# A change to a kernel

A Trainium2 kernel in raw Bass for eight cores. Each change is traced through the code before it is run; then its result is given, and at the end why.

## The inputs

From the reference program:

~~~python
D_MODEL = 1024
BATCH = 8
SEQ = 2048
DEPTH = 1
EPS = 1e-6
PLE_DIM = 256
S5_GROUP_CH = 16
S5_GROUPS = D_MODEL // 32
S5_WIDTH = S5_GROUPS * S5_GROUP_CH
S5_STATE = 64
LRU_HEAD_DIM = 64
LRU_WIDTH = D_MODEL
LRU_HEADS = LRU_WIDTH // LRU_HEAD_DIM
LRU_C = 8.0
CONV_WIDTH = 4
FFN_HIDDEN = -(-8 * D_MODEL // (3 * 256)) * 256
IN_COLS = S5_WIDTH + LRU_WIDTH + 2 * D_MODEL
def setup_inputs(seed: int = 0) -> dict:
    key = jax.random.key(seed)
    ks = jax.random.split(key, 40)
    f32 = jnp.float32
    def nrm(k, shape, scale):
        return jax.random.normal(k, shape, f32) * scale
    def gain(k, shape):
        return 1.0 + 0.01 * jax.random.normal(k, shape, f32)
    G, N, P = S5_GROUPS, S5_STATE, S5_GROUP_CH
    lam_re = -0.5 + 0.01 * jax.random.normal(ks[3], (DEPTH, G, N), f32)
    lam_im = jnp.pi * jnp.arange(N, dtype=f32)[None, None, :] + 0.01 * jax.random.normal(ks[4], (DEPTH, G, N), f32)
    log_dt = jax.random.uniform(ks[5], (DEPTH, G), f32, math.log(1e-3), math.log(1e-1))
    u_a = jax.random.uniform(ks[16], (DEPTH, LRU_WIDTH), f32, 0.9, 0.999)
    a_base = u_a ** (1.0 / LRU_C)
    lru_lambda = jnp.log(a_base) - jnp.log1p(-a_base)
    return {
        "x": nrm(ks[0], (BATCH, SEQ, D_MODEL), 1.0),
        "p": nrm(ks[1], (DEPTH, BATCH, SEQ, PLE_DIM), 1.0),
        "g_mix": gain(ks[2], (DEPTH, D_MODEL)),
        "w_in": nrm(ks[6], (DEPTH, D_MODEL, IN_COLS), D_MODEL ** -0.5),
        "b_in": nrm(ks[7], (DEPTH, IN_COLS), 0.01),
        "lam_re": lam_re,
        "lam_im": lam_im,
        "log_dt": log_dt,
        "s5_b_re": nrm(ks[8], (DEPTH, G, N, P), (2 * P) ** -0.5),
        "s5_b_im": nrm(ks[9], (DEPTH, G, N, P), (2 * P) ** -0.5),
        "s5_c_re": nrm(ks[10], (DEPTH, G, P, N), N ** -0.5),
        "s5_c_im": nrm(ks[11], (DEPTH, G, P, N), N ** -0.5),
        "s5_d": nrm(ks[12], (DEPTH, G, P), 1.0),
        "w_glu": nrm(ks[13], (DEPTH, S5_WIDTH, S5_WIDTH), S5_WIDTH ** -0.5),
        "b_glu": nrm(ks[14], (DEPTH, S5_WIDTH), 0.01),
        "conv_w": nrm(ks[15], (DEPTH, CONV_WIDTH, LRU_WIDTH), CONV_WIDTH ** -0.5),
        "conv_b": nrm(ks[17], (DEPTH, LRU_WIDTH), 0.01),
        "w_r": nrm(ks[18], (DEPTH, LRU_HEADS, LRU_HEAD_DIM, LRU_HEAD_DIM), LRU_HEAD_DIM ** -0.5),
        "b_r": nrm(ks[19], (DEPTH, LRU_HEADS, LRU_HEAD_DIM), 0.01),
        "w_i": nrm(ks[20], (DEPTH, LRU_HEADS, LRU_HEAD_DIM, LRU_HEAD_DIM), LRU_HEAD_DIM ** -0.5),
        "b_i": nrm(ks[21], (DEPTH, LRU_HEADS, LRU_HEAD_DIM), 0.01),
        "lru_lambda": lru_lambda,
        "w_a_out": nrm(ks[22], (DEPTH, S5_WIDTH, D_MODEL), S5_WIDTH ** -0.5),
        "w_b_out": nrm(ks[23], (DEPTH, LRU_WIDTH, D_MODEL), LRU_WIDTH ** -0.5),
        "w_o": nrm(ks[24], (DEPTH, D_MODEL, D_MODEL), D_MODEL ** -0.5),
        "g_ffn": gain(ks[25], (DEPTH, D_MODEL)),
        "w_ffn_gate": nrm(ks[26], (DEPTH, D_MODEL, FFN_HIDDEN), D_MODEL ** -0.5),
        "w_ffn_up": nrm(ks[27], (DEPTH, D_MODEL, FFN_HIDDEN), D_MODEL ** -0.5),
        "w_ffn_down": nrm(ks[28], (DEPTH, FFN_HIDDEN, D_MODEL), FFN_HIDDEN ** -0.5),
        "g_ple_gate": gain(ks[29], (DEPTH, D_MODEL)),
        "w_ple_gate": nrm(ks[30], (DEPTH, D_MODEL, D_MODEL), D_MODEL ** -0.5),
        "b_ple_gate": nrm(ks[31], (DEPTH, D_MODEL), 0.01),
        "w_ple": nrm(ks[32], (DEPTH, PLE_DIM, D_MODEL), PLE_DIM ** -0.5),
        "g_ple": gain(ks[33], (DEPTH, D_MODEL)),
        "g_final": gain(ks[34], (D_MODEL,)),
    }
~~~

## The kernel

This version passes the check below. Parts that the changes do not touch are left out, as marked.

~~~python
import math
from contextlib import ExitStack
import numpy as np
import concourse.bass as bass
import concourse.mybir as mybir
from concourse.bass_utils import run_bass_kernel_spmd
F32 = mybir.dt.float32
BF16 = mybir.dt.bfloat16
I32 = mybir.dt.int32
AF = mybir.ActivationFunctionType
ALU = mybir.AluOpType
D = 1024
L = 2048
TB = 512
NB = L // TB
PLE = 256
S5W = 512
FFN = 2816
T8 = 8
NCH = TB // T8
NSLOT = 9
SLOT = 2048
NTAB = 81
EPS = 1e-6
TWO_PI = float(2 * math.pi)
PI = 3.1415925
SQRT2 = float(math.sqrt(2.0))
C_BIN, C_BGLU, C_CONVW, C_CONVB, C_BR, C_BI, C_LAM, NCOL = 0, 28, 32, 64, 72, 80, 88, 96
G_MIX, G_FFN, G_PLEG, G_PLE, G_FIN = range(5)
E_UA, E_UB, E_GA, E_PA, E_GB, E_PB, E_WO, E_FF, E_DN, E_PL, E_PG, NENT = 0, 2, 6, 10, 12, 16, 20, 24, 46, 58, 59, 63
def order():
    out = []
    def add(kind, b, i=0, j=0):
        out.append((kind, b, i, j))
    add("init", 0)
    for kind, i in (("xl", 0), ("xl", 1), ("xq", 0), ("xs", 0), ("xl", 2), ("xq", 1), ("xs", 1), ("xl", 3), ("xt", 0), ("xq", 2), ("xs", 2), ("xt", 1), ("xq", 3), ("xs", 3),
                    ("xt", 2), ("xt", 3), ("ub", 0), ("ub", 1), ("k1", 0), ("lc", 0), ("ri", 0), ("lc", 1), ("ri", 1), ("ub", 2), ("k2", 0), ("lt", 0), ("lt", 1), ("ub", 3), ("lg", 0),
                    ("lc", 2), ("ri", 2), ("lc", 3), ("ri", 3), ("le", 0), ("k3", 0), ("ub", 4), ("lt", 2), ("lt", 3), ("ub", 5), ("lg", 1), ("k4", 0), ("lc", 4), ("ri", 4), ("lc", 5), ("ri", 5),
                    ("le", 1), ("ua", 0), ("ua", 1), ("bi", 0), ("ua", 2), ("ua", 3), ("bi", 1), ("lt", 4), ("lt", 5), ("ub", 6), ("ub", 7), ("k5", 0), ("lg", 2),
                    ("lc", 6), ("ri", 6), ("lc", 7), ("ri", 7), ("le", 2), ("sxm", 0), ("sxa", 0), ("sxb", 0), ("lt", 6), ("lt", 7), ("lg", 3),
                    ("sxc", 0), ("sxd", 0), ("sxm", 1), ("le", 3), ("sym", 0), ("sya", 0), ("sya", 1), ("syb", 0), ("syb", 1), ("bo", 0),
# ... lines 42 to 48 left out
    for b in range(NB):
        n = b + 1
        at = {}
        def plan(blk, table):
            for slot, kinds in table:
                at.setdefault(slot, []).extend((kind, blk, i, 0) for kind, i in kinds)
        if n < NB and b == 0:
            plan(n, (("M0", (("xq", 0), ("xq", 1), ("xs", 0), ("xl", 2), ("xs", 1), ("xl", 3))), ("M1", (("xt", 0), ("xt", 1), ("xq", 2), ("xs", 2))), ("M2", (("xq", 3), ("xs", 3), ("xt", 2))),
                     ("M3", (("xt", 3), ("ua", 0), ("ua", 1), ("bi", 0))), ("M4", (("ua", 2), ("ua", 3), ("bi", 1))), ("M5", (("ub", 0), ("ub", 1), ("lc", 0))),
                     ("M6", (("lc", 1),)), ("M7", (("ub", 2), ("ub", 3), ("ri", 0))), ("W0", (("ri", 1), ("lg", 0))), ("W1", (("lt", 0), ("lt", 1))), ("W3", (("le", 0),)),
                     ("F3", (("sxm", 0), ("lc", 2))), ("F4", (("sxa", 0), ("lc", 3))), ("F5", (("ri", 2), ("ub", 4))), ("F6", (("ri", 3), ("lt", 2), ("lt", 3), ("sxb", 0))),
                     ("F7", (("lg", 1), ("ub", 5), ("lc", 4), ("sxc", 0))), ("F8", (("lc", 5), ("sxd", 0))), ("F9", (("sym", 0), ("le", 1), ("sya", 0))),
                     ("F10", (("sya", 1), ("syb", 0), ("syb", 1), ("ri", 4), ("ub", 6))), ("F11", (("ri", 5), ("lt", 4), ("lt", 5), ("bo", 0), ("ub", 7))),
                     ("F12", (("lg", 2), ("lc", 6))), ("F13", (("lc", 7), ("sxm", 1))), ("F14", (("le", 2), ("sxa", 1))), ("F15", (("ri", 6), ("sxb", 1))), ("F16", (("ri", 7), ("lt", 6), ("lt", 7))),
                     ("F17", (("lg", 3), ("sxc", 1))), ("F18", (("sxd", 1), ("sym", 1))), ("F19", (("le", 3),)), ("F20", (("sya", 2),)), ("F21", (("sya", 3), ("syb", 2), ("syb", 3))),
                     ("D0", (("bo", 1),))))
        elif n < NB:
            plan(n, (("M1", (("sxm", 0),)), ("M2", (("sxa", 0), ("ub", 0))), ("M3", (("sxb", 0), ("ub", 1))), ("M4", (("sxc", 0), ("lc", 0))), ("M5", (("sxd", 0), ("lc", 1))),
                     ("M6", (("sym", 0), ("sya", 0), ("sya", 1), ("syb", 0), ("syb", 1))), ("M7", (("ub", 2), ("ub", 3), ("ri", 0), ("bo", 0))),
                     ("W0", (("ri", 1), ("lg", 0))), ("W1", (("lt", 0), ("lt", 1))), ("W3", (("le", 0),)),
                     ("F3", (("lc", 2),)), ("F4", (("lc", 3),)), ("F5", (("ri", 2), ("ub", 4))), ("F6", (("ri", 3), ("lt", 2), ("lt", 3))),
                     ("F7", (("lg", 1), ("ub", 5), ("lc", 4))), ("F8", (("lc", 5),)), ("F9", (("le", 1), ("ub", 6))),
                     ("F10", (("ri", 4),)), ("F11", (("ri", 5), ("lt", 4), ("lt", 5), ("ub", 7), ("sxm", 1))), ("F12", (("lg", 2), ("lc", 6), ("sxa", 1))), ("F13", (("lc", 7),)), ("F14", (("le", 2),)),
                     ("F15", (("ri", 6), ("sxb", 1))), ("F16", (("ri", 7), ("lt", 6), ("lt", 7))), ("F17", (("lg", 3), ("sxc", 1))), ("F18", (("sxd", 1), ("sym", 1))),
                     ("F19", (("le", 3),)), ("F20", (("sya", 2),)), ("F21", (("sya", 3), ("syb", 2), ("syb", 3))), ("D0", (("bo", 1),))))
        if n < NB:
            plan(n, (("D4", (("glm", 0),)), ("D5", (("gle", 0), ("glm", 1), ("gle", 1))), ("D6", (("gle", 2), ("gle", 3)))))
        if b + 2 < NB:
            plan(b + 2, (("D0", (("xl", 0), ("xl", 1))), ("D4", (("xq", 0),)), ("D5", (("xq", 1), ("xs", 0), ("xl", 2))), ("D6", (("xs", 1), ("xl", 3), ("xt", 0))), ("D7", (("xt", 1),)),
                         ("D8", (("xq", 2),)), ("D9", (("xs", 2), ("xq", 3))), ("D10", (("xs", 3), ("ga", 0), ("xt", 2))), ("D11", (("xt", 3),)),
                         ("P1", (("ua", 0), ("ua", 1), ("bi", 0))), ("P2", (("ua", 2), ("ua", 3), ("bi", 1)))))
        def beside(slot):
            out.extend(at.get(slot, []))
# ... lines 82 to 117 left out
        for c in range(3, 22):
# ... lines 119 to 122 left out
        for h in range(2):
# ... lines 124 to 128 left out
            for tt in range(4):
# ... lines 130 to 133 left out
                elif tt == 0:
                    add("nq", b, 1, 0)
                    beside("D10")
                elif tt == 1:
                    add("nq", b, 1, 1)
                    add("pe", b, 0)
                    add("pq", b, 0)
                    add("ns", b, 1, 0)
                    beside("D11")
                elif tt == 2:
                    add("nq", b, 1, 2)
                    add("ns", b, 1, 1)
                    beside("D12")
                else:
                    add("nq", b, 1, 3)
        for kind, i in (("pa", 0), ("nt", 0), ("nt", 1), ("ns", 2), ("pg", 0), ("ns", 3), ("nt", 2), ("pe", 1), ("pq", 1), ("px", 0), ("pg", 1), ("gm", 0), ("pa", 1), ("fq", 0), ("nt", 3),
                        ("pf", 0), ("pe", 2), ("pq", 2), ("px", 1), ("pg", 2), ("pa", 2), ("fq", 1), ("pf", 1), ("pe", 3), ("pq", 3), ("px", 2), ("pg", 3), ("pa", 3), ("fq", 2), ("pf", 2), ("px", 3)):
# ... lines 151 to 179 left out
SCAN_RING = ("xT", "ua", "ub", "r", "i")
def bank_table(steps):
    at, had, user = {}, [0] * 8, [None] * 8
# ... lines 183 to 185 left out
        kind = g[0]
        if kind in SCAN_RING:
# ... lines 188 to 191 left out
        if kind in ("y", "gl"):
# ... lines 193 to 195 left out
        if kind in ("wo", "pg"):
# ... lines 197 to 201 left out
        if kind in ("fg", "fu"):
            return 2 + (2 * g[2]) % 6 + (kind == "fu"), 1
        if kind in ("G", "Tp"):
            return 4 + g[1] % 4, 1
        if kind in ("gb", "pb") and g[2] == 0:
# ... lines 207 to 222 left out
def slab_table(steps):
    slabs, where, last = [], {}, []
    dn_used = 0
    def add(key, entry, n, end):
        where[key] = len(slabs)
        slabs.append((entry, n))
        last.append(end)
    for kind, b, i, j in steps:
        if kind in ("ua", "ub") and i % 2 == 0:
# ... lines 232 to 254 left out
        elif kind == "pe" and i == 0:
            add(("pT", b), -1 - b, 1024, ("e", b, 3))
            add(("pl", b), E_PL, 2048, ("e", b, 3))
            for q in range(4):
                add(("pg", b, q), E_PG + q, 2048, ("pg", b, 3))
    return slabs, where, last
ROOTS = ("xq", "nq", "pq", "fq")
def build_nc():
    nc = bass.Bass("TRN2", target_bir_lowering=False)
    def din(name, shape):
        return nc.dram_tensor(name, list(shape), F32, kind="ExternalInput").ap()
# ... lines 266 to 274 left out
    gains_d = din("gains", [5, D])
# ... lines 276 to 280 left out
    out_d = nc.dram_tensor("out", [L, D], F32, kind="ExternalOutput").ap()
    du_d = nc.dram_tensor("u_rows", [2, 256, 512], BF16).ap()
    dz_d = nc.dram_tensor("z_rows", [2, 256, 512], BF16).ap()
    steps = order()
    at = bank_table(steps)
# ... lines 286 to 290 left out
    for n, (kind, b, h, j) in enumerate(steps):
# ... lines 292 to 302 left out
    with ExitStack() as es:
        def sb(name, shape, dt):
            return es.enter_context(nc.sbuf_tensor(name, list(shape), dt))
# ... lines 306 to 320 left out
        gA = sb("gA", [128, D], F32)
        gB = sb("gB", [128, D], F32)
        gC = sb("gC", [128, D], F32)
# ... lines 324 to 336 left out
        xnf = sb("xnf", [128, 2 * D], BF16)
# ... lines 338 to 342 left out
        stat = sb("stat", [128, 20], F32)
        rcol = sb("rcol", [128, 20], F32)
        cst = sb("cst", [128, 3], F32)
        ps = es.enter_context(nc.psum_tensor("ps", [128, 8, 512], F32))
        def sem(name):
            return es.enter_context(nc.semaphore("s_" + name))
# ... lines 349 to 351 left out
        dn_pe = sem("dn_pe")
        dcol_d, dset, dident, dgate, dglu = sem("dcol_d"), sem("dset"), sem("dident"), sem("dgate"), sem("dglu")
        dgA, dgB, dgC = sem("dgA"), sem("dgB"), sem("dgC")
# ... lines 355 to 365 left out
        nq_a, ns_v, mrg_v = sem("nq_a"), sem("ns_v"), sem("mrg_v")
        pq_a, pg_a, px_v, fq_a, pf_v = sem("pq_a"), sem("pg_a"), sem("px_v"), sem("fq_a"), sem("pf_v")
# ... lines 368 to 373 left out
        hid_f = hid[:].bitcast(F32)
        E = hid[:, 0:7680]
        Cre, Cim = hid_f[:, 3840:4096], hid_f[:, 4096:4352]
        CB = hid[:, 8704:9728]
# ... lines 378 to 384 left out
        SET_A = 12
        SET_V = {"init": 15, "lam": 17, "logm": 18, "theta": 23, "theta8": 28, "ang": 30, "angle": 34, "mag": 36, "cos": 39,
                 "pow": 42, "cprime": 65, "E": 71}
        SET_P = 16
        def S(i):
            return stmp[:, i * 512:(i + 1) * 512]
        def F(i, n=1):
            return ftmp[:, i * 512:(i + n) * 512]
        def g(i):
            return near_f[:, 1024 + 16 * i:1024 + 16 * i + 16]
        def blk(buf, k):
            return buf[:, k * TB:(k + 1) * TB]
        def xr_tile(tt):
            return x_res[:, tt * D:(tt + 1) * D]
        def lru_buf(b, m, q):
            lent = hm[(b + 1) % 2][:].bitcast(F32)
            if m % 2 == 0:
                return lent[:, q * 512:(q + 1) * 512]
            return lent[:, 1536:2048] if q == 0 else F(1 + q)
        def gate_tmp(q):
            return hid_f[:, 2048 + q * 512:2560 + q * 512]
        def col(c):
            return colp[:, c:c + 1]
        def hc(c):
            return hcol[:, c:c + 1]
        def pair3(ap, h):
            return ap[:, h * 512:(h + 1) * 512].rearrange("q (i c) -> q i c", c=NCH)
        def v3(ap):
            return ap.rearrange("q (i c) -> q i c", c=NCH)
        def u_groups(f):
            return U[:, (f // 2) * 1024:(f // 2 + 1) * 1024].rearrange("q (i g c) -> q i g c", g=2, c=NCH)[:, :, f % 2, :]
        def sbf(part, h):
            return s_bf[:, part * 1056 + h * 528:part * 1056 + (h + 1) * 528].rearrange("q (i c) -> q i c", c=66)
        def fill_of(group):
            _, _, last, k, _ = at[group]
            return filled[last], k + 1
        def drain_of(group):
            _, _, last, k, _ = at[group]
            return drained[last], k + 1
        def drained_by(group):
            return drained[at[group][2]]
        def bank_of(group):
            first, n = at[group][:2]
            return ps[:, first, :] if n == 1 else ps[:, first:first + 2, :].rearrange("q n c -> q (n c)")
        def n_group(b, w, tt):
            return ("wo", b, tt) if w == 0 else ("dn", b, 1, tt)
        def root_of(kind, b, i=0, j=0):
            return root_p, 2 * roots[(kind, b, i, j)] + 2
        def dgA_for_mix(b):
            return 16 if b < 3 else 48
        def dgA_for_gate(b):
            return 32 if b == 0 else 64
        @block.sync
        def sp(e):
            for kind, b, i, j in steps:
                t0 = b * TB
                if kind == "init":
                    e.dma_start(out=colp[:], in_=colp_d).then_inc(dcol_d, 16)
                    e.dma_start(out=gA[:], in_=gains_d[G_MIX:G_MIX + 1, :].broadcast_to([128, D])).then_inc(dgA, 16)
                elif kind == "k1":
                    for o, a in ((near_f[:, 1024:1072], s5p_d), (iota, iota_d), (Craw, s5c_d), (Braw, s5b_d), (dtab[:], s5d_d)):
                        e.dma_start(out=o, in_=a).then_inc(dset, 16)
                    e.dma_start(out=gB[:], in_=gains_d[G_FFN:G_FFN + 1, :].broadcast_to([128, D])).then_inc(dgB, 16)
                    e.dma_start(out=gC[:], in_=gains_d[G_FIN:G_FIN + 1, :].broadcast_to([128, D])).then_inc(dgC, 16)
                elif kind == "xl":
# ... lines 450 to 455 left out
                elif kind == "bi":
                    e.wait_ge(*drain_of(("ua", b, 2 * i + 1)))
                    if b > 0:
                        e.wait_ge(du_r[i], 128 * b)
# ... lines 460 to 476 left out
                elif kind == "xr":
                    if b == 0:
                        e.wait_ge(set_v, SET_V["E"])
                    for tt in range(4):
                        if b > 0:
                            e.wait_ge(dout[tt], 16 * b)
                        e.dma_start(out=xr_tile(tt), in_=x_d[t0 + tt * 128:t0 + (tt + 1) * 128, :]).then_inc(dxr[tt], 16)
                elif kind == "ga":
                    e.wait_ge(xs_v, 4 * (b + 1))
                    e.dma_start(out=gA[:], in_=gains_d[G_PLEG:G_PLEG + 1, :].broadcast_to([128, D])).then_inc(dgA, 16)
                elif kind == "ffm" and i == 3:
                    e.wait_ge(ns_v, 8 * b + 4)
                    e.dma_start(out=gB[:], in_=gains_d[G_PLE:G_PLE + 1, :].broadcast_to([128, D])).then_inc(dgB, 16)
                elif kind == "gm" and b + 3 < NB:
                    e.wait_ge(ns_v, 8 * b + 8)
                    e.dma_start(out=gA[:], in_=gains_d[G_MIX:G_MIX + 1, :].broadcast_to([128, D])).then_inc(dgA, 16)
                elif kind == "pf":
                    e.wait_ge(pf_v, 4 * b + i + 1)
                    e.dma_start(out=out_d[t0 + i * 128:t0 + (i + 1) * 128, :], in_=xr_tile(i)).then_inc(dout[i], 16)
                    if i == 2 and b + 1 < NB:
                        e.wait_ge(*drain_of(("e", b, 3)))
                        e.dma_start(out=gB[:], in_=gains_d[G_FFN:G_FFN + 1, :].broadcast_to([128, D])).then_inc(dgB, 16)
            for tt in range(4):
                e.wait_ge(dout[tt], 16 * NB)
        @block.gpsimd
        def pool(e):
            def issue(n):
                if n >= NSLOT:
                    end = slab_end[n - NSLOT]
                    if isinstance(end, int):
                        e.wait_ge(dn_pe, end)
                    else:
                        e.wait_ge(*fill_of(end))
                entry, size = slabs[n]
                src = wall_d[entry] if entry >= 0 else p_d[-1 - entry]
                e.dma_start(out=slots[n % NSLOT][:, 0:size], in_=src[:, 0:size]).then_inc(dslab[n % NSLOT], 16)
            done = 0
            def chain():
                nonlocal done
                if done:
                    e.wait_ge(set_p, done)
                done += 1
            def root(ready, c):
                e.wait_ge(*ready)
                e.tensor_scalar(out=rcol[:, c:c + 1], in0=stat[:, c:c + 1], scalar1=1.0 / D, scalar2=EPS, op0=ALU.mult, op1=ALU.add).then_inc(root_p, 1)
                e.wait_ge(root_p, 2 * roots[steps[n]] + 1)
                e.tensor_tensor(out=rcol[:, c:c + 1], in0=rcol[:, c:c + 1], in1=half_col, op=ALU.pow).then_inc(root_p, 1)
# ... lines 524 to 537 left out
                        def rows(a):
                            return a[:, 128 * h:128 * h + 128].rearrange("q (i p) -> q i p", p=16).unsqueeze(2).broadcast_to([128, 8, 8, 16])
                        def power(a):
                            return a[:, 128 * h:128 * h + 128].rearrange("q (i d) -> q i d", d=16)[:, :, 0:8].unsqueeze(3).broadcast_to([128, 8, 8, 16])
                        def v4(a):
                            return a.rearrange("q (i t p) -> q i t p", t=8, p=16)
# ... lines 544 to 588 left out
            def slab(key):
                n = slab_of[key]
                e.wait_ge(dslab[n % NSLOT], 16 * (n // NSLOT + 1))
                return slots[n % NSLOT]
            def bank_for(group):
                for bank, k in at[group][4]:
                    e.wait_ge(drained[bank], k)
                return bank_of(group)
            def full(group):
                return filled[at[group][2]]
            def dense(group, w, c0, step, kt, rhs):
                bank = bank_for(group)
                for k in range(kt):
                    mm = e.matmul(bank, lhsT=w[:, c0 + k * step:c0 + k * step + 128], rhs=rhs(k), start=(k == 0), stop=(k == kt - 1))
                mm.then_inc(full(group), 1)
            def turned(group, src):
                bank = bank_for(group).bitcast(BF16)
                for k in range(8):
                    mm = e.transpose(out=bank[:, k * 128:(k + 1) * 128], in_=src[:, k * 128:(k + 1) * 128], identity=ident_bf[:])
                mm.then_inc(full(group), 1)
# ... lines 609 to 760 left out
        def act(e):
            def evict(group, out, in_, func, **kw):
                e.wait_ge(*fill_of(group))
                e.activation(out=out, in_=in_, func=func, **kw).then_inc(drained_by(group), 1)
            for kind, b, i, j in steps:
# ... lines 766 to 851 left out
                elif kind == "mg":
                    if i >= 2:
                        e.wait_ge(mrg_v, 8 * b + i - 1)
                    elif b == 0 and i == 0:
                        e.wait_ge(set_p, SET_P)
                    evict(("ga", b, i), gate_tmp(2 * (i % 2)), bank_of(("ga", b, i)), AF.Tanh, bias=hc(C_BIN + 12 + i), scale=0.5)
                    evict(("gb", b, i), gate_tmp(2 * (i % 2) + 1), bank_of(("gb", b, i)), AF.Tanh, bias=hc(C_BIN + 20 + i), scale=0.5)
                elif kind == "nq":
                    w = 4 + 4 * i + j
                    if j >= 2:
                        e.wait_ge(*fill_of(("nT", b, i, j - 2)))
                    elif i == 1:
                        e.wait_ge(*fill_of(("nT", b, 0, j + 2)))
                    elif b > 0:
                        e.wait_ge(*fill_of(("nT", b - 1, 1, j + 2)))
                    e.wait_ge(*drain_of(n_group(b, i, j)))
                    e.activation(out=xnf[:, (j % 2) * D:(j % 2 + 1) * D], in_=xr_tile(j), func=AF.Square, accum_out=stat[:, w:w + 1]).then_inc(nq_a, 1)
                elif kind == "nt":
                    evict(("nT", b, i, j), h2[:].rearrange("q (k t) -> q k t", t=TB)[:, :, j * 128:(j + 1) * 128],
                          bank_of(("nT", b, i, j)).bitcast(BF16).rearrange("q (k t) -> q k t", t=128), AF.Copy)
                elif kind == "ffe":
                    if i >= 2:
                        e.wait_ge(*drain_of(("fu", b, i - 2)))
                    elif b > 0:
                        e.wait_ge(px_v, 4 * b)
                    evict(("fg", b, i), F(i % 2), bank_of(("fg", b, i)), AF.Silu)
                elif kind == "pq":
                    k = 4 * b + i
                    if i == 0:
                        e.wait_ge(glu_v, 4 * min(b + 2, NB))
                    if k > 0:
                        e.wait_ge(pq_a, k)
                    e.wait_ge(*fill_of(("e", b, i)))
                    e.activation(out=F(2).bitcast(BF16), in_=bank_of(("e", b, i)), func=AF.Square, accum_out=stat[:, 12 + i:13 + i]).then_inc(pq_a, 1)
                elif kind == "pg":
                    e.wait_ge(*fill_of(("pg", b, i)))
                    e.activation(out=bank_of(("pg", b, i)), in_=bank_of(("pg", b, i)), func=AF.Tanh, scale=0.5).then_inc(pg_a, 1)
                elif kind == "fq":
                    k = 4 * b + i
                    if k > 0:
                        e.wait_ge(fq_a, k)
                    e.wait_ge(px_v, k + 1)
                    e.activation(out=F(3).bitcast(BF16), in_=xr_tile(i), func=AF.Square, accum_out=stat[:, 16 + i:17 + i]).then_inc(fq_a, 1)
        @block.vector
        def dve(e):
            done = 0
            def chain():
                nonlocal done
                if done:
                    e.wait_ge(set_v, done)
                done += 1
            def zero(ap, value=0.0):
                nonlocal done
                e.memset(ap, value).then_inc(set_v, 1)
                done += 1
            def tt_(out, a, c, op=ALU.mult):
                chain()
                e.tensor_tensor(out=out, in0=a, in1=c, op=op).then_inc(set_v, 1)
            def ts_(out, a, s1, s2=None, op0=ALU.mult, op1=None):
                chain()
                if op1 is None:
                    e.tensor_scalar(out=out, in0=a, scalar1=s1, scalar2=None, op0=op0).then_inc(set_v, 1)
                else:
                    e.tensor_scalar(out=out, in0=a, scalar1=s1, scalar2=s2, op0=op0, op1=op1).then_inc(set_v, 1)
            def reduce_angle(dst, src, whole, part):
                ts_(whole, src, 1.0 / TWO_PI)
                chain()
                e.tensor_copy(out=part, in_=whole).then_inc(set_v, 1)
                chain()
                e.scalar_tensor_tensor(out=dst, in0=part, scalar=-TWO_PI, in1=src, op0=ALU.mult, op1=ALU.add).then_inc(set_v, 1)
                ts_(dst, dst, -PI, PI, ALU.max, ALU.min)
            def mark(name):
                assert done == SET_V[name], (name, done)
            tab3 = ang.rearrange("q (i d) -> q i d", d=NTAB)
            scr3 = scr.rearrange("q (i d) -> q i d", d=NTAB)
            for kind, b, i, j in steps:
# ... lines 928 to 1021 left out
                elif kind == "xs":
                    n = 4 * b + i
                    if i == 0:
                        e.wait_ge(dgA, dgA_for_mix(b))
                    e.wait_ge(*root_of("xq", b, i))
                    e.scalar_tensor_tensor(out=xn[i % 2], in0=stmp[:, (i % 2) * 1024:(i % 2 + 1) * 1024], scalar=rcol[:, i:i + 1], in1=gA[:], op0=ALU.mult, op1=ALU.mult).then_inc(xs_v, 1)
                elif kind == "lc":
                    m = 8 * b + i
# ... lines 1030 to 1033 left out
                    if m > 0:
                        e.wait_ge(conv_v, v0)
                    e.wait_ge(*drain_of(("ub", b, i)))
                    e.tensor_copy(out=ub[:, 0:3], in_=halo[:, 3 * i:3 * i + 3]).then_inc(conv_v, 1)
                    e.wait_ge(conv_v, v0 + 1)
                    e.tensor_copy(out=halo[:, 3 * i:3 * i + 3], in_=ub[:, TB:TB + 3]).then_inc(conv_v, 1)
# ... lines 1040 to 1127 left out
                elif kind == "mg":
                    ga, gb = gate_tmp(2 * (i % 2)), gate_tmp(2 * (i % 2) + 1)
                    for name, gate, t in (("pa", "ga", ga), ("pb", "gb", gb)):
                        e.wait_ge(*drain_of((gate, b, i)))
                        e.wait_ge(*fill_of((name, b, i)))
                        e.scalar_tensor_tensor(out=t, in0=t, scalar=1.0, in1=bank_of((name, b, i)), op0=ALU.add, op1=ALU.mult).then_inc(drained_by((name, b, i)), 1)
                    e.wait_ge(*drain_of(("pb", b, i)))
                    e.tensor_tensor(out=blk(hid, i), in0=gb, in1=ga, op=ALU.add).then_inc(mrg_v, 1)
                elif kind == "we":
                    t = xr_tile(i)
                    e.wait_ge(dxr[i], 16 * (b + 1))
                    e.wait_ge(*fill_of(("wo", b, i)))
                    e.scalar_tensor_tensor(out=t, in0=bank_of(("wo", b, i)), scalar=0.25, in1=t, op0=ALU.mult, op1=ALU.add).then_inc(drained_by(("wo", b, i)), 1)
                elif kind == "ns":
                    w = 4 + 4 * i + j
                    if j == 0:
                        if i == 0:
                            e.wait_ge(dgB, 16 * (2 * b + 1))
                        else:
                            e.wait_ge(dgA, dgA_for_gate(b))
                    e.wait_ge(*root_of("nq", b, i, j))
                    e.scalar_tensor_tensor(out=xnf[:, (j % 2) * D:(j % 2 + 1) * D], in0=xr_tile(j), scalar=rcol[:, w:w + 1], in1=(gB if i == 0 else gA)[:], op0=ALU.mult, op1=ALU.mult).then_inc(ns_v, 1)
                elif kind == "ffe":
                    e.wait_ge(*drain_of(("fg", b, i)))
                    e.wait_ge(*fill_of(("fu", b, i)))
                    e.tensor_tensor(out=blk(hid, i), in0=F(i % 2), in1=bank_of(("fu", b, i)), op=ALU.mult).then_inc(drained_by(("fu", b, i)), 1)
                elif kind == "dne":
                    t = xr_tile(j)[:, i * 512:(i + 1) * 512]
                    e.wait_ge(ns_v, 8 * b + 4)
                    e.wait_ge(*fill_of(("dn", b, i, j)))
                    e.tensor_tensor(out=t, in0=t, in1=bank_of(("dn", b, i, j)), op=ALU.add).then_inc(drained_by(("dn", b, i, j)), 1)
                elif kind == "pa":
                    k = 4 * b + i
                    if i == 0:
                        e.wait_ge(dgB, 16 * (2 * b + 2))
                        e.wait_ge(*drain_of(("fu", b, 21)))
                    if k > 0:
                        e.wait_ge(px_v, k)
                    e.wait_ge(*root_of("pq", b, i))
                    e.scalar_tensor_tensor(out=F(0, 2), in0=bank_of(("e", b, i)), scalar=rcol[:, 12 + i:13 + i], in1=gB[:], op0=ALU.mult, op1=ALU.mult).then_inc(drained_by(("e", b, i)), 1)
                elif kind == "px":
                    k = 4 * b + i
                    et = F(0, 2)
                    e.wait_ge(*drain_of(("e", b, i)))
                    e.wait_ge(pg_a, k + 1)
                    e.scalar_tensor_tensor(out=et, in0=bank_of(("pg", b, i)), scalar=1.0, in1=et, op0=ALU.add, op1=ALU.mult).then_inc(drained_by(("pg", b, i)), 1)
                    e.wait_ge(*drain_of(("pg", b, i)))
                    e.wait_ge(*drain_of(("dn", b, 1, i)))
                    e.wait_ge(ns_v, 8 * b + 4 + i + 1)
                    e.scalar_tensor_tensor(out=xr_tile(i), in0=et, scalar=0.5, in1=xr_tile(i), op0=ALU.mult, op1=ALU.add).then_inc(px_v, 1)
                elif kind == "pf":
                    if b == 0 and i == 0:
                        e.wait_ge(dgC, 16)
                    e.wait_ge(*root_of("fq", b, i))
                    e.scalar_tensor_tensor(out=xr_tile(i), in0=xr_tile(i), scalar=rcol[:, 16 + i:17 + i], in1=gC[:], op0=ALU.mult, op1=ALU.mult).then_inc(pf_v, 1)
    return nc
def _host_layout(inp):
# ... lines 1185 to 1187 left out
    def put(c0, vec):
        v = np.asarray(vec, dtype=f).reshape(-1, 128)
        colp[:, c0:c0 + v.shape[0]] = v.T
# ... lines 1191 to 1199 left out
    def pairs(a):
        return np.ascontiguousarray(a.reshape(16, 2, 64, -1).transpose(1, 2, 0, 3).reshape(128, -1))
# ... lines 1202 to 1205 left out
    s5d = np.tile(sq(inp["s5_d"]).T, (T8, 1))
# ... lines 1207 to 1218 left out
    def cols(w, c0, n):
        return w.reshape(-1, 128, w.shape[1])[:, :, c0:c0 + n].transpose(1, 0, 2).reshape(128, -1)
# ... lines 1221 to 1224 left out
    def lay(entry, *parts):
        a = np.concatenate(parts, 1)
        wall[entry, :, :a.shape[1]] = a
# ... lines 1228 to 1267 left out
~~~

## The check

Each version is built for the chip and then run in the instruction-level simulator with its race detector on. The run must end, and the outputs must be finite and agree with the reference within bounds. A version can fail by a data race, a semaphore race, a deadlock, NaN or inf, wrong values, a read of memory that it has not written, or a refusal by the build. The simulator fills memory that was never written with NaN and refuses most reads of bytes that still belong to an earlier tile.

## Change 1, to the kernel above

~~~diff
--- before.py
+++ after.py
@@ -55,28 +55,28 @@
         if n < NB and b == 0:
             plan(n, (("M0", (("xq", 0), ("xq", 1), ("xs", 0), ("xl", 2), ("xs", 1), ("xl", 3))), ("M1", (("xt", 0), ("xt", 1), ("xq", 2), ("xs", 2))), ("M2", (("xq", 3), ("xs", 3), ("xt", 2))),
                      ("M3", (("xt", 3), ("ua", 0), ("ua", 1), ("bi", 0))), ("M4", (("ua", 2), ("ua", 3), ("bi", 1))), ("M5", (("ub", 0), ("ub", 1), ("lc", 0))),
-                     ("M6", (("lc", 1),)), ("M7", (("ub", 2), ("ub", 3), ("ri", 0))), ("W0", (("ri", 1), ("lg", 0))), ("W1", (("lt", 0), ("lt", 1))), ("W3", (("le", 0),)),
-                     ("F3", (("sxm", 0), ("lc", 2))), ("F4", (("sxa", 0), ("lc", 3))), ("F5", (("ri", 2), ("ub", 4))), ("F6", (("ri", 3), ("lt", 2), ("lt", 3), ("sxb", 0))),
-                     ("F7", (("lg", 1), ("ub", 5), ("lc", 4), ("sxc", 0))), ("F8", (("lc", 5), ("sxd", 0))), ("F9", (("sym", 0), ("le", 1), ("sya", 0))),
-                     ("F10", (("sya", 1), ("syb", 0), ("syb", 1), ("ri", 4), ("ub", 6))), ("F11", (("ri", 5), ("lt", 4), ("lt", 5), ("bo", 0), ("ub", 7))),
-                     ("F12", (("lg", 2), ("lc", 6))), ("F13", (("lc", 7), ("sxm", 1))), ("F14", (("le", 2), ("sxa", 1))), ("F15", (("ri", 6), ("sxb", 1))), ("F16", (("ri", 7), ("lt", 6), ("lt", 7))),
-                     ("F17", (("lg", 3), ("sxc", 1))), ("F18", (("sxd", 1), ("sym", 1))), ("F19", (("le", 3),)), ("F20", (("sya", 2),)), ("F21", (("sya", 3), ("syb", 2), ("syb", 3))),
-                     ("D0", (("bo", 1),))))
+                     ("M6", (("lc", 1),)), ("M7", (("ub", 2), ("ub", 3), ("ri", 0))), ("W0", (("ri", 1),)), ("W3", (("lt", 0), ("lt", 1))),
+                     ("F2", (("lg", 0), ("sxm", 0), ("lc", 2))), ("F3", (("sxa", 0), ("lc", 3))), ("F4", (("le", 0), ("ub", 4))), ("F5", (("ri", 2), ("sxb", 0))), ("F6", (("ri", 3),)),
+                     ("F7", (("lt", 2), ("lt", 3), ("lg", 1), ("ub", 5), ("lc", 4), ("sxc", 0))), ("F8", (("lc", 5), ("sxd", 0))), ("F9", (("le", 1),)),
+                     ("F10", (("ri", 4), ("ub", 6))), ("F11", (("ri", 5), ("lt", 4), ("lt", 5), ("ub", 7), ("sym", 0))),
+                     ("F12", (("sya", 0), ("sya", 1), ("lg", 2), ("lc", 6), ("syb", 0), ("syb", 1), ("bo", 0), ("sxm", 1))), ("F13", (("sxa", 1), ("lc", 7))), ("F14", (("le", 2),)), ("F15", (("ri", 6), ("sxb", 1))),
+                     ("F16", (("ri", 7), ("lt", 6), ("lt", 7))), ("F17", (("lg", 3), ("sxc", 1))), ("F18", (("sxd", 1),)), ("F19", (("le", 3),)), ("F20", (("sym", 1),)), ("F21", (("sya", 2), ("sya", 3))),
+                     ("D0", (("syb", 2), ("syb", 3), ("bo", 1)))))
         elif n < NB:
             plan(n, (("M1", (("sxm", 0),)), ("M2", (("sxa", 0), ("ub", 0))), ("M3", (("sxb", 0), ("ub", 1))), ("M4", (("sxc", 0), ("lc", 0))), ("M5", (("sxd", 0), ("lc", 1))),
-                     ("M6", (("sym", 0), ("sya", 0), ("sya", 1), ("syb", 0), ("syb", 1))), ("M7", (("ub", 2), ("ub", 3), ("ri", 0), ("bo", 0))),
-                     ("W0", (("ri", 1), ("lg", 0))), ("W1", (("lt", 0), ("lt", 1))), ("W3", (("le", 0),)),
-                     ("F3", (("lc", 2),)), ("F4", (("lc", 3),)), ("F5", (("ri", 2), ("ub", 4))), ("F6", (("ri", 3), ("lt", 2), ("lt", 3))),
-                     ("F7", (("lg", 1), ("ub", 5), ("lc", 4))), ("F8", (("lc", 5),)), ("F9", (("le", 1), ("ub", 6))),
-                     ("F10", (("ri", 4),)), ("F11", (("ri", 5), ("lt", 4), ("lt", 5), ("ub", 7), ("sxm", 1))), ("F12", (("lg", 2), ("lc", 6), ("sxa", 1))), ("F13", (("lc", 7),)), ("F14", (("le", 2),)),
-                     ("F15", (("ri", 6), ("sxb", 1))), ("F16", (("ri", 7), ("lt", 6), ("lt", 7))), ("F17", (("lg", 3), ("sxc", 1))), ("F18", (("sxd", 1), ("sym", 1))),
-                     ("F19", (("le", 3),)), ("F20", (("sya", 2),)), ("F21", (("sya", 3), ("syb", 2), ("syb", 3))), ("D0", (("bo", 1),))))
+                     ("M6", (("sym", 0), ("sya", 0), ("sya", 1), ("syb", 0), ("syb", 1))), ("M7", (("ub", 2), ("ub", 3), ("ri", 0), ("bo", 0))), ("W0", (("ri", 1),)), ("W3", (("lt", 0), ("lt", 1))),
+                     ("F2", (("lg", 0), ("lc", 2), ("sxm", 1))), ("F3", (("sxa", 1), ("lc", 3))), ("F4", (("le", 0), ("ub", 4))), ("F5", (("ri", 2), ("sxb", 1))), ("F6", (("ri", 3),)),
+                     ("F7", (("lt", 2), ("lt", 3), ("lg", 1), ("ub", 5), ("lc", 4))), ("F8", (("lc", 5), ("ub", 6))), ("F9", (("le", 1),)), ("F10", (("ri", 4), ("sxc", 1))), ("F11", (("ri", 5), ("lt", 4), ("lt", 5), ("ub", 7))),
+                     ("F12", (("lg", 2), ("lc", 6))), ("F13", (("lc", 7), ("sxd", 1))), ("F14", (("le", 2),)), ("F15", (("ri", 6),)), ("F16", (("ri", 7), ("lt", 6), ("lt", 7))), ("F17", (("lg", 3), ("sym", 1))),
+                     ("F19", (("le", 3),)), ("F20", (("sya", 2), ("sya", 3))), ("F21", (("syb", 2), ("syb", 3))), ("D0", (("bo", 1),))))
         if n < NB:
             plan(n, (("D4", (("glm", 0),)), ("D5", (("gle", 0), ("glm", 1), ("gle", 1))), ("D6", (("gle", 2), ("gle", 3)))))
         if b + 2 < NB:
             plan(b + 2, (("D0", (("xl", 0), ("xl", 1))), ("D4", (("xq", 0),)), ("D5", (("xq", 1), ("xs", 0), ("xl", 2))), ("D6", (("xs", 1), ("xl", 3), ("xt", 0))), ("D7", (("xt", 1),)),
-                         ("D8", (("xq", 2),)), ("D9", (("xs", 2), ("xq", 3))), ("D10", (("xs", 3), ("ga", 0), ("xt", 2))), ("D11", (("xt", 3),)),
+                         ("D9", (("xq", 2),)), ("D10", (("xs", 2), ("xq", 3))), ("D11", (("xs", 3), ("ga", 0), ("xt", 2))), ("P0", (("xt", 3),)),
                          ("P1", (("ua", 0), ("ua", 1), ("bi", 0))), ("P2", (("ua", 2), ("ua", 3), ("bi", 1)))))
+        for i in range(4):
+            at.setdefault(f"D{7 + i}", []).extend((("pe", b, i, 0), ("pq", b, i, 0), ("pa", b, i, 0)))
         def beside(slot):
             out.extend(at.get(slot, []))
         for i in range(8):
@@ -115,6 +115,7 @@
         add("ffh", b, 1)
         for c in range(3):
             add("ffe", b, c)
+        beside("F2")
         for c in range(3, 22):
             add("ffm", b, c)
             if c > 3:
@@ -131,23 +132,15 @@
                 add("dne", b, h, tt)
                 if h == 0:
                     beside(f"D{3 + tt}")
-                elif tt == 0:
-                    add("nq", b, 1, 0)
-                    beside("D10")
-                elif tt == 1:
-                    add("nq", b, 1, 1)
-                    add("pe", b, 0)
-                    add("pq", b, 0)
-                    add("ns", b, 1, 0)
-                    beside("D11")
-                elif tt == 2:
-                    add("nq", b, 1, 2)
-                    add("ns", b, 1, 1)
-                    beside("D12")
                 else:
-                    add("nq", b, 1, 3)
-        for kind, i in (("pa", 0), ("nt", 0), ("nt", 1), ("ns", 2), ("pg", 0), ("ns", 3), ("nt", 2), ("pe", 1), ("pq", 1), ("px", 0), ("pg", 1), ("gm", 0), ("pa", 1), ("fq", 0), ("nt", 3),
-                        ("pf", 0), ("pe", 2), ("pq", 2), ("px", 1), ("pg", 2), ("pa", 2), ("fq", 1), ("pf", 1), ("pe", 3), ("pq", 3), ("px", 2), ("pg", 3), ("pa", 3), ("fq", 2), ("pf", 2), ("px", 3)):
+                    add("nq", b, 1, tt)
+                    if tt > 0:
+                        add("ns", b, 1, tt - 1)
+                    beside(f"D{10 + tt}")
+                    if tt == 2:
+                        add("nt", b, 1, 0)
+        for kind, i in (("nt", 1), ("pg", 0), ("ns", 3), ("nt", 2), ("px", 0), ("pg", 1), ("gm", 0), ("nt", 3), ("fq", 0), ("px", 1), ("pf", 0), ("pg", 2), ("fq", 1), ("px", 2), ("pf", 1),
+                        ("pg", 3), ("fq", 2), ("pf", 2), ("px", 3)):
             if kind in ("nt", "ns"):
                 add(kind, b, 1, i)
             else:
@@ -255,6 +248,7 @@
         elif kind == "pe" and i == 0:
             add(("pT", b), -1 - b, 1024, ("e", b, 3))
             add(("pl", b), E_PL, 2048, ("e", b, 3))
+        elif kind == "pg" and i == 0:
             for q in range(4):
                 add(("pg", b, q), E_PG + q, 2048, ("pg", b, 3))
     return slabs, where, last
@@ -401,6 +395,8 @@
             if m % 2 == 0:
                 return lent[:, q * 512:(q + 1) * 512]
             return lent[:, 1536:2048] if q == 0 else F(1 + q)
+        def emb(i):
+            return F(2 * i, 2) if i < 2 else hid_f[:, (i - 2) * 1024:(i - 1) * 1024]
         def gate_tmp(q):
             return hid_f[:, 2048 + q * 512:2560 + q * 512]
         def col(c):
@@ -430,10 +426,6 @@
             return ("wo", b, tt) if w == 0 else ("dn", b, 1, tt)
         def root_of(kind, b, i=0, j=0):
             return root_p, 2 * roots[(kind, b, i, j)] + 2
-        def dgA_for_mix(b):
-            return 16 if b < 3 else 48
-        def dgA_for_gate(b):
-            return 32 if b == 0 else 64
         @block.sync
         def sp(e):
             for kind, b, i, j in steps:
@@ -445,7 +437,7 @@
                     for o, a in ((near_f[:, 1024:1072], s5p_d), (iota, iota_d), (Craw, s5c_d), (Braw, s5b_d), (dtab[:], s5d_d)):
                         e.dma_start(out=o, in_=a).then_inc(dset, 16)
                     e.dma_start(out=gB[:], in_=gains_d[G_FFN:G_FFN + 1, :].broadcast_to([128, D])).then_inc(dgB, 16)
-                    e.dma_start(out=gC[:], in_=gains_d[G_FIN:G_FIN + 1, :].broadcast_to([128, D])).then_inc(dgC, 16)
+                    e.dma_start(out=gC[:], in_=gains_d[G_PLE:G_PLE + 1, :].broadcast_to([128, D])).then_inc(dgC, 16)
                 elif kind == "xl":
                     n = 4 * b + i
                     if i < 2 and b > 0:
@@ -483,19 +475,18 @@
                         e.dma_start(out=xr_tile(tt), in_=x_d[t0 + tt * 128:t0 + (tt + 1) * 128, :]).then_inc(dxr[tt], 16)
                 elif kind == "ga":
                     e.wait_ge(xs_v, 4 * (b + 1))
-                    e.dma_start(out=gA[:], in_=gains_d[G_PLEG:G_PLEG + 1, :].broadcast_to([128, D])).then_inc(dgA, 16)
+                    e.dma_start(out=gA[:], in_=gains_d[G_FIN:G_FIN + 1, :].broadcast_to([128, D])).then_inc(dgA, 16)
                 elif kind == "ffm" and i == 3:
                     e.wait_ge(ns_v, 8 * b + 4)
-                    e.dma_start(out=gB[:], in_=gains_d[G_PLE:G_PLE + 1, :].broadcast_to([128, D])).then_inc(dgB, 16)
-                elif kind == "gm" and b + 3 < NB:
+                    e.dma_start(out=gB[:], in_=gains_d[G_PLEG:G_PLEG + 1, :].broadcast_to([128, D])).then_inc(dgB, 16)
+                elif kind == "gm" and b + 1 < NB:
                     e.wait_ge(ns_v, 8 * b + 8)
-                    e.dma_start(out=gA[:], in_=gains_d[G_MIX:G_MIX + 1, :].broadcast_to([128, D])).then_inc(dgA, 16)
+                    e.dma_start(out=gB[:], in_=gains_d[G_FFN:G_FFN + 1, :].broadcast_to([128, D])).then_inc(dgB, 16)
                 elif kind == "pf":
                     e.wait_ge(pf_v, 4 * b + i + 1)
                     e.dma_start(out=out_d[t0 + i * 128:t0 + (i + 1) * 128, :], in_=xr_tile(i)).then_inc(dout[i], 16)
-                    if i == 2 and b + 1 < NB:
-                        e.wait_ge(*drain_of(("e", b, 3)))
-                        e.dma_start(out=gB[:], in_=gains_d[G_FFN:G_FFN + 1, :].broadcast_to([128, D])).then_inc(dgB, 16)
+                    if i == 3 and b == 0:
+                        e.dma_start(out=gA[:], in_=gains_d[G_MIX:G_MIX + 1, :].broadcast_to([128, D])).then_inc(dgA, 16)
             for tt in range(4):
                 e.wait_ge(dout[tt], 16 * NB)
         @block.gpsimd
@@ -858,14 +849,15 @@
                     evict(("gb", b, i), gate_tmp(2 * (i % 2) + 1), bank_of(("gb", b, i)), AF.Tanh, bias=hc(C_BIN + 20 + i), scale=0.5)
                 elif kind == "nq":
                     w = 4 + 4 * i + j
-                    if j >= 2:
-                        e.wait_ge(*fill_of(("nT", b, i, j - 2)))
-                    elif i == 1:
-                        e.wait_ge(*fill_of(("nT", b, 0, j + 2)))
-                    elif b > 0:
-                        e.wait_ge(*fill_of(("nT", b - 1, 1, j + 2)))
+                    q = 8 * b + 4 * i + j
+                    if q > 0:
+                        e.wait_ge(nq_a, q)
+                    if i == 1:
+                        e.wait_ge(dn_pe, 6 * b + 6)
+                    elif j == 0:
+                        e.wait_ge(mrg_v, 8 * (b + 1))
                     e.wait_ge(*drain_of(n_group(b, i, j)))
-                    e.activation(out=xnf[:, (j % 2) * D:(j % 2 + 1) * D], in_=xr_tile(j), func=AF.Square, accum_out=stat[:, w:w + 1]).then_inc(nq_a, 1)
+                    e.activation(out=gate_tmp(0).bitcast(BF16), in_=xr_tile(j), func=AF.Square, accum_out=stat[:, w:w + 1]).then_inc(nq_a, 1)
                 elif kind == "nt":
                     evict(("nT", b, i, j), h2[:].rearrange("q (k t) -> q k t", t=TB)[:, :, j * 128:(j + 1) * 128],
                           bank_of(("nT", b, i, j)).bitcast(BF16).rearrange("q (k t) -> q k t", t=128), AF.Copy)
@@ -876,22 +868,21 @@
                         e.wait_ge(px_v, 4 * b)
                     evict(("fg", b, i), F(i % 2), bank_of(("fg", b, i)), AF.Silu)
                 elif kind == "pq":
-                    k = 4 * b + i
-                    if i == 0:
+                    if i == 1:
                         e.wait_ge(glu_v, 4 * min(b + 2, NB))
-                    if k > 0:
-                        e.wait_ge(pq_a, k)
+                    elif i == 0:
+                        e.wait_ge(*drain_of(("fu", b, 21)))
+                    else:
+                        e.wait_ge(dn_pe, 6 * b + 2 + i)
                     e.wait_ge(*fill_of(("e", b, i)))
-                    e.activation(out=F(2).bitcast(BF16), in_=bank_of(("e", b, i)), func=AF.Square, accum_out=stat[:, 12 + i:13 + i]).then_inc(pq_a, 1)
+                    e.activation(out=emb(i)[:, 0:512].bitcast(BF16), in_=bank_of(("e", b, i)), func=AF.Square, accum_out=stat[:, 12 + i:13 + i]).then_inc(pq_a, 1)
                 elif kind == "pg":
                     e.wait_ge(*fill_of(("pg", b, i)))
                     e.activation(out=bank_of(("pg", b, i)), in_=bank_of(("pg", b, i)), func=AF.Tanh, scale=0.5).then_inc(pg_a, 1)
                 elif kind == "fq":
                     k = 4 * b + i
-                    if k > 0:
-                        e.wait_ge(fq_a, k)
                     e.wait_ge(px_v, k + 1)
-                    e.activation(out=F(3).bitcast(BF16), in_=xr_tile(i), func=AF.Square, accum_out=stat[:, 16 + i:17 + i]).then_inc(fq_a, 1)
+                    e.activation(out=emb(i)[:, 0:512].bitcast(BF16), in_=xr_tile(i), func=AF.Square, accum_out=stat[:, 16 + i:17 + i]).then_inc(fq_a, 1)
         @block.vector
         def dve(e):
             done = 0
@@ -1021,8 +1012,8 @@
                     mark("E")
                 elif kind == "xs":
                     n = 4 * b + i
-                    if i == 0:
-                        e.wait_ge(dgA, dgA_for_mix(b))
+                    if i == 0 and b in (0, 3):
+                        e.wait_ge(dgA, 16 if b == 0 else 48)
                     e.wait_ge(*root_of("xq", b, i))
                     e.scalar_tensor_tensor(out=xn[i % 2], in0=stmp[:, (i % 2) * 1024:(i % 2 + 1) * 1024], scalar=rcol[:, i:i + 1], in1=gA[:], op0=ALU.mult, op1=ALU.mult).then_inc(xs_v, 1)
                 elif kind == "lc":
@@ -1141,12 +1132,15 @@
                 elif kind == "ns":
                     w = 4 + 4 * i + j
                     if j == 0:
-                        if i == 0:
-                            e.wait_ge(dgB, 16 * (2 * b + 1))
-                        else:
-                            e.wait_ge(dgA, dgA_for_gate(b))
+                        e.wait_ge(dgB, 16 * (2 * b + i + 1))
+                    if j >= 2:
+                        e.wait_ge(*fill_of(("nT", b, i, j - 2)))
+                    elif i == 1:
+                        e.wait_ge(*fill_of(("nT", b, 0, j + 2)))
+                    elif b > 0:
+                        e.wait_ge(*fill_of(("nT", b - 1, 1, j + 2)))
                     e.wait_ge(*root_of("nq", b, i, j))
-                    e.scalar_tensor_tensor(out=xnf[:, (j % 2) * D:(j % 2 + 1) * D], in0=xr_tile(j), scalar=rcol[:, w:w + 1], in1=(gB if i == 0 else gA)[:], op0=ALU.mult, op1=ALU.mult).then_inc(ns_v, 1)
+                    e.scalar_tensor_tensor(out=xnf[:, (j % 2) * D:(j % 2 + 1) * D], in0=xr_tile(j), scalar=rcol[:, w:w + 1], in1=gB[:], op0=ALU.mult, op1=ALU.mult).then_inc(ns_v, 1)
                 elif kind == "ffe":
                     e.wait_ge(*drain_of(("fg", b, i)))
                     e.wait_ge(*fill_of(("fu", b, i)))
@@ -1157,17 +1151,13 @@
                     e.wait_ge(*fill_of(("dn", b, i, j)))
                     e.tensor_tensor(out=t, in0=t, in1=bank_of(("dn", b, i, j)), op=ALU.add).then_inc(drained_by(("dn", b, i, j)), 1)
                 elif kind == "pa":
-                    k = 4 * b + i
-                    if i == 0:
-                        e.wait_ge(dgB, 16 * (2 * b + 2))
-                        e.wait_ge(*drain_of(("fu", b, 21)))
-                    if k > 0:
-                        e.wait_ge(px_v, k)
+                    if b == 0 and i == 0:
+                        e.wait_ge(dgC, 16)
                     e.wait_ge(*root_of("pq", b, i))
-                    e.scalar_tensor_tensor(out=F(0, 2), in0=bank_of(("e", b, i)), scalar=rcol[:, 12 + i:13 + i], in1=gB[:], op0=ALU.mult, op1=ALU.mult).then_inc(drained_by(("e", b, i)), 1)
+                    e.scalar_tensor_tensor(out=emb(i), in0=bank_of(("e", b, i)), scalar=rcol[:, 12 + i:13 + i], in1=gC[:], op0=ALU.mult, op1=ALU.mult).then_inc(drained_by(("e", b, i)), 1)
                 elif kind == "px":
                     k = 4 * b + i
-                    et = F(0, 2)
+                    et = emb(i)
                     e.wait_ge(*drain_of(("e", b, i)))
                     e.wait_ge(pg_a, k + 1)
                     e.scalar_tensor_tensor(out=et, in0=bank_of(("pg", b, i)), scalar=1.0, in1=et, op0=ALU.add, op1=ALU.mult).then_inc(drained_by(("pg", b, i)), 1)
@@ -1176,10 +1166,10 @@
                     e.wait_ge(ns_v, 8 * b + 4 + i + 1)
                     e.scalar_tensor_tensor(out=xr_tile(i), in0=et, scalar=0.5, in1=xr_tile(i), op0=ALU.mult, op1=ALU.add).then_inc(px_v, 1)
                 elif kind == "pf":
-                    if b == 0 and i == 0:
-                        e.wait_ge(dgC, 16)
+                    if b < 2 and i == 0:
+                        e.wait_ge(dgA, 32 * (b + 1))
                     e.wait_ge(*root_of("fq", b, i))
-                    e.scalar_tensor_tensor(out=xr_tile(i), in0=xr_tile(i), scalar=rcol[:, 16 + i:17 + i], in1=gC[:], op0=ALU.mult, op1=ALU.mult).then_inc(pf_v, 1)
+                    e.scalar_tensor_tensor(out=xr_tile(i), in0=xr_tile(i), scalar=rcol[:, 16 + i:17 + i], in1=gA[:], op0=ALU.mult, op1=ALU.mult).then_inc(pf_v, 1)
     return nc
 def _host_layout(inp):
     f = np.float32
~~~

### Trace

1. Hunks in order.
 - `order`, plans for n: `lg`, `lt`, `le`, `sx*`, `sy*` and `bo` move among W/F/D slots, with a new slot F2.
 - Plan for b+2: `xq`, `xs` and `ga` move one slot later, `xt` 3 goes to P0.
 - `pe`, `pq`, `pa` for i = 0..3 go to D7..D10.
 - Loop h = 1: `ns` runs one trip behind `nq`, and `nt` 0 sits at tt = 2. The tail list is shortened.
 - `slab_table`: the four `pg` slabs are added at `pg` 0.
 - New `emb(i)`: F(0,2), F(2,2), hid_f 0:1024, hid_f 1024:2048.
 - Gains: gC holds G_PLE, gA alternates G_MIX and G_FIN, gB alternates G_FFN and G_PLEG.
 - `nq` scratch becomes `gate_tmp(0)`. `pq` and `fq` scratch becomes the first half of `emb(i)`. Waits for xnf move from `nq` to `ns`.

2. gA, dgA. `init` gives 16 (G_MIX). `ga` carries the planned block, so b is 2 in trip 0 and 3 in trip 1. At b = 2 it waits `xs_v` 12, so every `xs` of blocks 0..2 is finished; the load brings dgA to 32. `pf` of block 0 waits `32 * (b + 1)` = 32. After `pf` (0,3) SP has waited `pf_v` 4, so all four reads of G_FIN are done; G_MIX brings 48. `xs` (3,0) waits 48. `ga` b = 3 waits `xs_v` 16 and brings 64; `pf` of block 1 waits 64. Blocks 2 and 3 read the same G_FIN on a queue that already waited. No two loads are in flight together.

3. gB, dgB. `k1` gives 16. In block 0 `ffm` 3 waits `ns_v` 4 and brings 32; `gm` waits `ns_v` 8 and brings 48. `ns` waits `16 * (2 * b + i + 1)`: 16, 32, then 48, 64; for b = 3, 112 and 128. Loads number 1 + 4 + 3 = 8, that is 128, which matches. `pa` no longer reads gB, so the removed wait on the drain of `e` 3 has nothing left to guard. gC is loaded once, and `pa` (0,0) waits dgC 16 before its first read.

4. xnf. `nq` no longer writes it. `ns` j = 0,1 of i = 1 waits `nT` (b,0,2) and (b,0,3); j = 2,3 waits `nT` (b,1,0) and (b,1,1). Does the transpose precede in step order? At tt = 2 come `ns` 1, D12, `nt` 0; at tt = 3 `ns` 2; then `nt` 1 precedes `ns` 3 in the list. Each wait names an earlier step, so xnf forms no cycle.

5. `nq` scratch, hid_f 2048:2560, is hid blocks 8 and 9. For i = 0, j = 0 waits `mrg_v` 8(b+1): every read of the gate buffers is done, and `wo` needs only merged blocks 0..7. Later j wait `nq_a` q, with q = 8b+4i+j, the exact count of earlier increments. `ffe` writes blocks 8 and 9 on the vector engine after `ns` waited the roots of all four `nq`, so that order holds too.

6. For i = 1 the scratch must follow the down-projection's reads of blocks 8 and 9 in both halves. The wait is `dn_pe` 6b+6. The increments are in left-out lines. The three constants, 6b+4 for `emb(2)` (blocks 0..3), 6b+5 for `emb(3)` (blocks 4..7) and 6b+6 for blocks 8, 9, fit three increments per half, one per slab of four blocks, since 22 blocks of 512 columns over 2048-column slabs make six slabs a half and E_DN has 12 entries. This is consistent, not proven.

7. `emb(0)`, F(0) and F(1). `pq` 0 on ScalarE writes F(0) after the drain of `fu` 21; the last reader of F(0) is `ffe` 20, earlier in VectorE's queue, which the Trainium skill's PSUM page calls strict FIFO. What of the next block's `ffe` 0, which waits only `px_v` 4b, against `fq` 0 writing F(0)? On the vector queue `pf` 0 precedes `px` 3, and `pf` 0 waits `root_of("fq")`, which follows `fq` 0. So `px_v` 4b implies `fq` 0 completed.

8. `emb(1)`, F(2) and F(3). The LRU borrows both for odd m. `pq` 1 at D8 waits `glu_v` 4·min(b+2, 4), which for b = 0 is 8, after `gle` at D5 and D6. The old `pq` 0 carried the same wait for F(2), and the old F(3) writes followed it on the same queue. Return direction: the next `ri` 1 is at W0; its waits are left out. The old code had to cover `fq` 3 in F(3) and `pq` 3 in F(2); now `fq` 1 is last in F(2). `pf` 1 waits the root of `fq` 1 before `px` 3, so anything ordered after `px_v` 4(b+1) or the last `fq` is ordered.

9. `emb(2)` and `emb(3)` in hid. Writers are `pq` (after `dn_pe`), `pa` (after the root), `px`, `fq` (after `px_v`). The next writer is `mg` of the following block. For blocks 0..3, `pf` 2 waited the root of `fq` 2, earlier on the vector queue. For blocks 4..7 the same needs `pf` 3 before `mg` 4; where `fq` 3 and `pf` 3 are emitted is left out. The fresh tile load `xr` of the next block waits `dout[3]`, but that does not by itself settle the place.

10. Removed self-waits. `pq_a` k and `fq_a` k guarded a shared scratch; now each i has its own, and the stat columns differ. `px_v` k in `pa` guarded the shared F(0,2), now split. `mg` writes `gate_tmp(0)` after `nq` (b-1,1,3) on the same ScalarE: `fq` 0 waits `px_v`, and `px` 0 follows `ns` 3, which waited that root. Ordered.

11. Tail order. `pg` i needs `nt` i: `pg` 0 after `nt` 0, `pg` 1 after `nt` 2, `pg` 2 and 3 after `nt` 3. `px` 0 follows `ns` 3 and `pg` 0. `pa` 0..3 precede all `px`. `gm` on SP waits `ns_v` 8b+8, satisfied by `ns` 3 without any later SP step. No cycle.

12. LRU order: `lg` 0 before `lc` 2, `lg` 1 before `lc` 4, `lg` 2 before `lc` 6, and `le` k before `lt` 2k+2. The prologue also runs `lc` 2 and 3 before `le` 0, so the new relative order already occurs. `sxm`, `sxa`..`sxd`, `sym`, `sya`, `syb`, `bo` stay in sequence per half.

13. Slabs. `pT` and `pl` are held from D7 to D10. After them come at most the remaining down slabs and then four `pg` slabs, which are needed only after `e` 3; the slab nine later is not needed before D10. No slot cycle appears.

14. PSUM banks. Could `pe` at D7, or `nt` (b,1,0) at tt = 2, take a bank that an open down group of h = 1 holds, so that TensorE waits for a drain behind itself? The placement of `e`, `nT` and `dn` is in left-out lines of `bank_table`, and the call of `beside("P0")` is left out too. The old `pe` 0 already ran at tt = 1 with groups 2 and 3 of h = 1 open. Printed lines show no clash, nor do they exclude one.

15. Weighing: semaphore counts, gain contents and the buffer reuse that is visible all close. The riskiest new access is the scratch and `emb` in hid while the down projection still reads it; `e.wait_ge(dn_pe, 6 * b + 6)` for the scratch and `e.wait_ge(dn_pe, 6 * b + 2 + i)` for `emb` close it under the count in step 6. The remaining doubt is a bank deadlock at `pe` or `nt` 0, which is ranked above a race. The forecast is a pass.

Verdict before the run: it passes the check (chance of passing: 66 in 100).

### Result

The version passed the check. It also gave the right result on a Trainium2 chip.

## Why change 1 passed

A near version failed with a data race:

~~~text
RaceCondition: Single-core race (core 0)
WRITE(xnf) without proper synchronization with prior op WRITE(xnf) which is DVE instruction #420, but this WRITE is only synchronized with DVE instructions through #417.
Prior Instruction I-10449 : DVE TensorScalarPtr out=[dt.bfloat16@xnf_set:[[2048, 128], [1, 1024]]] in=[dt.float32@x_res_set+2048:[[4096, 128], [1, 1024]], dt.float32@rcol_set+10:[[20, 128], [1, 1]], dt.float32@gB_set:[[1024, 128], [1, 1024]]] op0=AluOpType.mult reverse0=False op1=AluOpType.mult reverse1=False apply_transpose=False is_tensor_scalar_addr=False is_scalar_tensor_tensor=True is_tensor_tensor_scan=False negate_second_output=False  update:S[s_ns_v]++1
[cut]
~~~

From that version to this one (the hunks that bear on the fault; 2 others are left out):

~~~diff
--- before.py
+++ after.py
@@ -140,5 +140,5 @@
                     if tt == 2:
                         add("nt", b, 1, 0)
-        for kind, i in (("nt", 1), ("ns", 2), ("pg", 0), ("ns", 3), ("nt", 2), ("px", 0), ("pg", 1), ("gm", 0), ("nt", 3), ("fq", 0), ("px", 1), ("pf", 0), ("pg", 2), ("fq", 1), ("px", 2), ("pf", 1),
+        for kind, i in (("nt", 1), ("pg", 0), ("ns", 3), ("nt", 2), ("px", 0), ("pg", 1), ("gm", 0), ("nt", 3), ("fq", 0), ("px", 1), ("pf", 0), ("pg", 2), ("fq", 1), ("px", 2), ("pf", 1),
                         ("pg", 3), ("fq", 2), ("pf", 2), ("px", 3)):
             if kind in ("nt", "ns"):
~~~

It holds because each half of `xnf` is rewritten only after its last reader: `ns` j >= 2 has `e.wait_ge(*fill_of(("nT", b, i, j - 2)))`, and `order` emits every `ns` of i = 1 once: 0 to 2 through `add("ns", b, 1, tt - 1)`, 3 in the tail.

The near version broke the second condition. Its tail still listed `("ns", 2)` although the loop already adds that step at tt = 3. The named prior, DVE #420, reads `x_res` at 2048 and `rcol` at 10 = 4 + 4 + 2, so it is `ns` (i = 1, j = 2).

The second write is cut off, but the next `ns` on that half in the near version's step order is the duplicate. Its latest handshake with VectorE is `root_of("nq", b, 1, 2)`, and that `nq` waits on the drain of `dn` (b, 1, 2). Counting vector steps from there (`dne` of tt = 2, `ns` 1, `dne` of tt = 3, `ns` 2) gives 417 to 420, exactly the message's pair.

The message supplies the rule: the checker wants a wait between the two writes, even on one in-order queue. The Trainium skill calls VectorE strict FIFO, so the overwrite alone may be harmless there. The extra `ns_v` count would still make `8 * b + 8` true early. The message does not show that effect.

The trace in hindsight. The forecast was right. Step 4 decided it: it followed `xnf` and listed the `ns` steps, though it never asked whether each is emitted once.

Step 6's reason does not support its count: "three increments per half, one per slab of four blocks". Its own six slabs a half would give 12 per block at one per slab, while the waits top out at 6b+6, so not every slab can be counted. The increments are left out, so the printed code does not show which are.

Step 1 is false: "`xq`, `xs` and `ga` move one slot later". `xq` 0, 1 and `xs` 0, 1 stay at D4 to D6.

Steps 6, 8, 9, 13 and 14 leaned on left-out lines. The pass settles, for the simulator, step 14's bank deadlock, step 9's `mg` 4 after `pf` 3, and the `dn_pe` counts as used.

To carry over. When steps of a hand-written order move from a tail list into a loop, count how often each step is emitted; a repeat rewrites its buffer without a handshake and shifts every later count on its semaphore.
